# Moving the low-part weight subtraction from GpSimd to the vector engine and re-pacing the convolution taps

A Trainium2 kernel in Tile, reviewed for correctness before it was run.

## The reference

~~~python
import jax, jax.numpy as jnp
from jax import lax
import numpy as np
D_MODEL = 1024
BATCH = 1
SEQ = 1024
DEPTH = 1
DEC_BATCH = 1
DEC_SEQ = 64
PAST_LEN = 512
CHUNK = 64
N_META = 16
HEAD_DIM = 64
D_ATT = D_MODEL // 2
D_CONV = D_MODEL - D_ATT
N_HEADS = D_ATT // HEAD_DIM
N_KV = 2
GROUP = N_HEADS // N_KV
KV_DIM = N_KV * HEAD_DIM
WINDOW = 128
BAND_CHUNKS = -(-WINDOW // CHUNK) + 1
CONV_W = 31
RMS_EPS = 1e-6
LN_EPS = 1e-5
ATTN_SCALE = HEAD_DIM ** -0.5
SPLIT_IDX = [D_ATT, D_ATT + KV_DIM, D_ATT + 2 * KV_DIM, 2 * D_ATT + 2 * KV_DIM,
             2 * D_ATT + 2 * KV_DIM + 2 * D_CONV]
D_IN = 2 * D_ATT + 2 * KV_DIM + 3 * D_CONV
kernel_name = "hymba_swa_sink_conformer_conv_stream_step"
def _rms(x, g):
    xf = x.astype(jnp.float32)
    y = xf * lax.rsqrt(jnp.mean(xf * xf, axis=-1, keepdims=True) + RMS_EPS)
    return (y * g.astype(jnp.float32)).astype(x.dtype)
def _layernorm(x, g, b):
    xf = x.astype(jnp.float32)
    mu = jnp.mean(xf, axis=-1, keepdims=True)
    xc = xf - mu
    y = xc * lax.rsqrt(jnp.mean(xc * xc, axis=-1, keepdims=True) + LN_EPS)
    return (y * g.astype(jnp.float32) + b.astype(jnp.float32)).astype(x.dtype)
def _alibi_slopes():
    h = jnp.arange(1, N_HEADS + 1, dtype=jnp.float32)
    return (2.0 ** (-8.0 * h / N_HEADS)).reshape(N_KV, GROUP)
def _split(z):
    lead = z.shape[:-1]
    q, k, v, ga, glu, gb = jnp.split(z, SPLIT_IDX, axis=-1)
    q = q.reshape(lead + (N_KV, GROUP, HEAD_DIM))
    k = k.reshape(lead + (N_KV, HEAD_DIM))
    v = v.reshape(lead + (N_KV, HEAD_DIM))
    a, b = jnp.split(glu, 2, axis=-1)
    u = a * jax.nn.sigmoid(b)
    return q, k, v, ga, u, gb
def _sink_attention(q, k, v, bias, sinks):
    s = jnp.einsum('bnqkgd,bnjkd->bnkgqj', q, k).astype(jnp.float32) * ATTN_SCALE + bias
    sink = sinks.astype(jnp.float32).reshape(N_KV, GROUP, 1, 1)
    m = jnp.maximum(jnp.max(s, axis=-1, keepdims=True), sink)
    e = jnp.exp(s - m)
    p = e / (jnp.sum(e, axis=-1, keepdims=True) + jnp.exp(sink - m))
    return jnp.einsum('bnkgqj,bnjkd->bnqkgd', p.astype(v.dtype), v)
def _prompt_attention(q, k, v, mk, mv, sinks):
    b, s = q.shape[0], q.shape[1]
    nc = s // CHUNK
    qc = q.reshape(b, nc, CHUNK, N_KV, GROUP, HEAD_DIM)
    def band(t, mt):
        tc = t.reshape(b, nc, CHUNK, N_KV, HEAD_DIM)
        tp = jnp.concatenate(
            [jnp.zeros((b, BAND_CHUNKS - 1, CHUNK, N_KV, HEAD_DIM), t.dtype), tc], axis=1)
        rows = [tp[:, j:j + nc] for j in range(BAND_CHUNKS)]
        meta = jnp.broadcast_to(mt, (b, nc, N_META, N_KV, HEAD_DIM))
        return jnp.concatenate([meta] + rows, axis=2)
    kb = band(k, mk)
    vb = band(v, mv)
    span = BAND_CHUNKS * CHUNK
    qi = jnp.arange(CHUNK)
    kj = jnp.arange(span)
    dist = jnp.abs(qi[:, None] + (BAND_CHUNKS - 1) * CHUNK - kj[None, :]).astype(jnp.float32)
    alibi = -_alibi_slopes()[:, :, None, None] * dist
    key_chunk = jnp.arange(nc)[:, None] - (BAND_CHUNKS - 1) + kj[None, :] // CHUNK
    band_bias = jnp.where((key_chunk >= 0)[:, None, None, None, :], alibi, -jnp.inf)
    bias = jnp.concatenate(
        [jnp.zeros((nc, N_KV, GROUP, CHUNK, N_META), jnp.float32), band_bias], axis=-1)
    out = _sink_attention(qc, kb, vb, bias[None], sinks)
    return out.reshape(b, s, D_ATT)
def _sample_attention(q, k, v, mk, mv, ck, cv, sinks):
    b, t = q.shape[0], q.shape[1]
    rows = ck.shape[1]
    def keys(new, cache, mt):
        meta = jnp.broadcast_to(mt, (b, N_META, N_KV, HEAD_DIM))
        return jnp.concatenate([meta, cache, new], axis=1)[:, None]
    qpos = jnp.arange(t)
    kpos = jnp.arange(rows + t) - rows
    dist = jnp.abs(qpos[:, None] - kpos[None, :]).astype(jnp.float32)
    alibi = -_alibi_slopes()[:, :, None, None] * dist
    bias = jnp.concatenate(
        [jnp.zeros((N_KV, GROUP, t, N_META), jnp.float32), alibi], axis=-1)
    out = _sink_attention(q[:, None], keys(k, ck, mk), keys(v, cv, mv), bias[None, None], sinks)
    return out.reshape(b, t, D_ATT)
def _dwconv(x, w):
    return lax.conv_general_dilated(
        x, w[:, None, :].astype(x.dtype), window_strides=(1,), padding='VALID',
        dimension_numbers=('NWC', 'WIO', 'NWC'), feature_group_count=x.shape[-1])
def _conv_branch(u, left, conv_w, ln_g, ln_b, w_pw):
    h = _dwconv(jnp.concatenate([left, u], axis=1), conv_w)
    h = jax.nn.silu(_layernorm(h, ln_g, ln_b))
    return h @ w_pw
def _merge(att, ga, conv, gb, g_att, g_conv, w_out, g_post):
    y = jnp.concatenate([_rms(att, g_att) * jax.nn.silu(ga),
                         _rms(conv, g_conv) * jax.nn.silu(gb)], axis=-1) @ w_out
    return _rms(y, g_post)
def setup_inputs(seed: int = 0) -> dict:
    key = jax.random.key(seed)
    ks = jax.random.split(key, 18)
    rows = min(WINDOW, PAST_LEN)
    f32 = jnp.float32
    nrm = lambda k, shp: jax.random.normal(k, shp, f32)
    return {
        "x_prompt": nrm(ks[0], (BATCH, SEQ, D_MODEL)),
        "x_sample": nrm(ks[1], (DEC_BATCH, DEC_SEQ, D_MODEL)),
        "cache_k": nrm(ks[2], (DEPTH, DEC_BATCH, rows, N_KV, HEAD_DIM)),
        "cache_v": nrm(ks[3], (DEPTH, DEC_BATCH, rows, N_KV, HEAD_DIM)),
        "state_conv": 0.5 * nrm(ks[4], (DEPTH, DEC_BATCH, CONV_W - 1, D_CONV)),
        "meta_tokens": nrm(ks[5], (N_META, D_MODEL)),
        "g_pre": 1.0 + 0.05 * nrm(ks[6], (DEPTH, D_MODEL)),
        "w_in": nrm(ks[7], (DEPTH, D_MODEL, D_IN)) * D_MODEL ** -0.5,
        "sinks": 0.5 * nrm(ks[8], (DEPTH, N_HEADS)),
        "g_att": 1.0 + 0.05 * nrm(ks[9], (DEPTH, D_ATT)),
        "conv_w": nrm(ks[10], (DEPTH, CONV_W, D_CONV)) * CONV_W ** -0.5,
        "ln_g": 1.0 + 0.05 * nrm(ks[11], (DEPTH, D_CONV)),
        "ln_b": 0.02 * nrm(ks[12], (DEPTH, D_CONV)),
        "w_pw": nrm(ks[13], (DEPTH, D_CONV, D_CONV)) * D_CONV ** -0.5,
        "g_conv": 1.0 + 0.05 * nrm(ks[14], (DEPTH, D_CONV)),
        "w_out": nrm(ks[15], (DEPTH, D_ATT + D_CONV, D_MODEL)) * (D_ATT + D_CONV) ** -0.5,
        "g_post": 1.0 + 0.05 * nrm(ks[16], (DEPTH, D_MODEL)),
    }
def reference(x_prompt, x_sample, cache_k, cache_v, state_conv, meta_tokens, g_pre, w_in,
              sinks, g_att, conv_w, ln_g, ln_b, w_pw, g_conv, w_out, g_post):
    h_p = x_prompt
    h_s = x_sample
    mh = meta_tokens
    b_p = x_prompt.shape[0]
    nk_p, nv_p, nc_p, nk_s, nv_s, nc_s = [], [], [], [], [], []
    for l in range(DEPTH):
        mq, mk, mv, mga, mu, mgb = _split(_rms(mh, g_pre[l]) @ w_in[l])
        meta_left = jnp.concatenate(
            [jnp.zeros((max(CONV_W - 1 - N_META, 0), D_CONV), mu.dtype), mu[-(CONV_W - 1):]], axis=0)
        q, k, v, ga, u, gb = _split(_rms(h_p, g_pre[l]) @ w_in[l])
        att = _prompt_attention(q, k, v, mk, mv, sinks[l])
        conv = _conv_branch(u, jnp.broadcast_to(meta_left, (b_p, CONV_W - 1, D_CONV)),
                            conv_w[l], ln_g[l], ln_b[l], w_pw[l])
        h_p = h_p + _merge(att, ga, conv, gb, g_att[l], g_conv[l], w_out[l], g_post[l])
        nk_p.append(k[:, -WINDOW:])
        nv_p.append(v[:, -WINDOW:])
        nc_p.append(u[:, -(CONV_W - 1):])
        rows = cache_k.shape[2]
        qs, ks_, vs, gas, us, gbs = _split(_rms(h_s, g_pre[l]) @ w_in[l])
        att_s = _sample_attention(qs, ks_, vs, mk, mv, cache_k[l], cache_v[l], sinks[l])
        conv_s = _conv_branch(us, state_conv[l], conv_w[l], ln_g[l], ln_b[l], w_pw[l])
        h_s = h_s + _merge(att_s, gas, conv_s, gbs, g_att[l], g_conv[l], w_out[l], g_post[l])
        nk_s.append(jnp.concatenate([cache_k[l], ks_], axis=1)[:, -rows:])
        nv_s.append(jnp.concatenate([cache_v[l], vs], axis=1)[:, -rows:])
        nc_s.append(jnp.concatenate([state_conv[l], us], axis=1)[:, -(CONV_W - 1):])
        if l + 1 < DEPTH:
            m_att = _sink_attention(mq[None, None], mk[None, None], mv[None, None],
                                    jnp.zeros((1, 1, N_KV, GROUP, N_META, N_META), jnp.float32),
                                    sinks[l])[0, 0].reshape(N_META, D_ATT)
            m_conv = _conv_branch(mu[None], jnp.zeros((1, CONV_W - 1, D_CONV), mu.dtype),
                                  conv_w[l], ln_g[l], ln_b[l], w_pw[l])[0]
            mh = mh + _merge(m_att, mga, m_conv, mgb, g_att[l], g_conv[l], w_out[l], g_post[l])
    new_k_prompt = jnp.stack(nk_p, axis=0)
    new_v_prompt = jnp.stack(nv_p, axis=0)
    new_conv_prompt = jnp.stack(nc_p, axis=0)
    new_k_sample = jnp.stack(nk_s, axis=0)
    new_v_sample = jnp.stack(nv_s, axis=0)
    new_conv_sample = jnp.stack(nc_s, axis=0)
    return (h_p, h_s, new_k_prompt, new_v_prompt, new_conv_prompt,
            new_k_sample, new_v_sample, new_conv_sample)
_drawn_inputs = setup_inputs
def setup_inputs(seed=0):
    import zlib
    import numpy as np
    out = dict(_drawn_inputs(seed))
    spreads = {}
    factors = {'sinks': 8.0, 'ln_b': 5.586}
    for name, (base, spread) in spreads.items():
        noise = np.random.default_rng([zlib.crc32(name.encode()), seed]).standard_normal(out[name].shape)
        drawn = base * np.exp(spread * noise) if base else spread * noise
        out[name] = __import__('jax').numpy.asarray(drawn.astype(out[name].dtype))
    for name, factor in factors.items():
        out[name] = (out[name] * factor).astype(out[name].dtype)
    return out
~~~

## The kernel before

This version passed the check below.

Parts that the change does not touch are left out, as marked.

~~~python
from contextlib import ExitStack, contextmanager
import numpy as np
import concourse.bass as bass
import concourse.tile as tile
from concourse import mybir
from concourse.masks import make_identity
from concourse._compat import with_exitstack
F32 = mybir.dt.float32
F32R = mybir.dt.float32r
AF = mybir.ActivationFunctionType
ALU = mybir.AluOpType
P = 128
D = 1024
SEQ = 1024
DEC = 64
META = 16
NTOK = SEQ + DEC + META
NQ = SEQ + DEC
KT = D // P
HD = 64
NH = 8
W = 31
LEFT = W - 1
UW = LEFT + SEQ + LEFT + DEC
HW = UW - LEFT
SOFF = SEQ + LEFT
CH = ((0, 384), (384, 768), (768, NTOK))
LNC = ((0, 280), (280, 560), (560, 840), (840, HW))
LNR = ((0, 384), (384, 768), (768, HW))
NCHUNK = SEQ // HD
NKEY = 192 + META + 1
RMS_EPS = 1e-6
LN_EPS = 1e-5
QT, AT, BT, GAT, GBT = 0, 4, 8, 12, 16
KM, VM = 20, 21
PW = 22
WORDER = [AT, BT, AT + 1, BT + 1, KM, AT + 2, BT + 2, VM, AT + 3, BT + 3] + [
    QT, QT + 1, QT + 2, QT + 3, GBT, GBT + 1, GBT + 2, GAT, GBT + 3, GAT + 1, GAT + 2, GAT + 3, PW, PW + 1]
@with_exitstack
def layer_kernel(ctx: ExitStack, tc: tile.TileContext, x, x_fm, w_in, w_pw, w_out, vec, g_post,
# ... lines 41 to 51 left out
    class Engine:
        def __init__(self, engine):
            self.engine = engine
        def __getattr__(self, name):
# ... lines 56 to 59 left out
            return call
    act, dve, pool = Engine(nc.scalar), Engine(nc.vector), Engine(nc.gpsimd)
    def mm(*a, **k):
        return tc.keep_in_program_order(nc.tensor.matmul(*a, **k))
    def tp(*a, **k):
        return tc.keep_in_program_order(nc.tensor.transpose(*a, **k))
    const = ctx.enter_context(tc.tile_pool(name="const", bufs=1))
    bigp = ctx.enter_context(tc.tile_pool(name="bigp", bufs=1))
    wp = ctx.enter_context(tc.tile_pool(name="wp", bufs=2))
    m4 = ctx.enter_context(tc.tile_pool(name="m4", bufs=2))
    sm = ctx.enter_context(tc.tile_pool(name="sm", bufs=2))
    psum = ctx.enter_context(tc.tile_pool(name="psum", bufs=1, space=bass.MemoryType.PSUM))
    def ps_tile(tag, bufs, name):
        return psum.tile([P, 512], F32, tag=tag, bufs=bufs, name=name)
# ... lines 74 to 76 left out
        return ps_tile("mm", 3, name)
    def qtile(name, shape, dt=F32):
        return sm.tile(list(shape), dt, tag="qb", bufs=1, name=name)
    def any_ps(i, name):
        return ps_tile(*(("mm", 3), ("s", 2), ("pt", 2))[i % 3], name)
    def slot(tag, name, shape=(P, 1152), dt=F32):
        return m4.tile(list(shape), dt, tag=tag, bufs=4 if tag == "B" else 2, name=name)
    URG = -100000
    ident = const.tile([P, P], F32, name="ident")
    make_identity(nc, ident)
    ones_m = const.tile([P, P], F32, name="ones_m")
    dve.memset(ones_m, 1.0 / 512.0)
    mhalf = const.tile([P, 1], F32, name="mhalf")
    dve.memset(mhalf, -0.5)
    zero = const.tile([P, 1], F32, name="zero")
    dve.memset(zero, 0.0)
    warm = const.tile([P, 1], F32, name="warm")
    act.activation(warm, mhalf, AF.Sigmoid)
    vt = const.tile([P, 28 + 4 * W], F32, name="vec_t")
    bias = const.tile([P, 4, NKEY], F32, name="bias")
    kwh = [[const.tile([P, NKEY + 1], F32R, name=f"kwh{i}_{g}") for g in range(2)] for i in range(2)]
    kwl = [const.tile([P, NKEY + 1], F32R, name=f"kwl{i}") for i in range(2)]
    vB = [const.tile([P, P], F32, name=f"vB{i}") for i in range(2)]
    kTb = sm.tile([P, NTOK], F32, tag="kT", bufs=1, name="kTb")
    vtok = sm.tile([P, 9, P], F32, tag="vT", bufs=1, name="vtok")
    H = const.tile([P, 4, HW], F32, name="H")
    sqc = const.tile([P, HW], F32, name="sqc")
    ra = const.tile([P, 9], F32, name="ra")
    rc = const.tile([P, 9], F32, name="rc")
    g_pre = vt[:, 0:8]
    g_ac = vt[:, 8:16]
    ln_g = vt[:, 16:20]
    ln_b = vt[:, 20:24]
    snk = vt[:, 24:28]
    def conv_w(i, j):
        return vt[:, 28 + i * W + j:29 + i * W + j]
    raws = {}
    halves = {}
    pre = {}
    def load_raw(p, parts=((0, KT),)):
        if p < len(WORDER) and (p not in raws or parts[0][0]):
            m = WORDER[p]
            src = w_in[m] if m < PW else w_pw[m - PW]
            if not parts[0][0]:
                raws[p] = wp.tile([P, KT, P], F32, tag="wraw", bufs=2, name=f"wraw{m}") if p != 2 else None
            for a, b in parts:
                if p == 2:
                    dst = halves[a] = sm.tile([P, 4, P], F32, tag="asq", bufs=2, name=f"wraw{m}_{a}")
                else:
                    dst = raws[p][:, a:b]
                nc.sync.dma_start(dst, src[:, a * P:b * P].rearrange("p (k c) -> p k c", c=P))
    def split_w(p, on_dve=False, dst=None, a=0, b=KT):
        m = WORDER[p]
        load_raw(p)
        if not a:
            pre[m] = dst or (wp.tile([P, KT, P], F32R, tag="whi", name=f"whi{m}"),
                             wp.tile([P, KT, P], F32R, tag="wlo", name=f"wlo{m}"))
        hi, lo = pre[m]
        raw, hi, lo = halves[a] if p == 2 else raws[p][:, a:b], hi[:, a:b], lo[:, a:b]
        if on_dve:
            dve.tensor_copy(hi, raw)
        else:
            act.activation(hi, raw, AF.Copy)
        pool.tensor_tensor(out=lo, in0=raw, in1=hi.bitcast(F32), op=ALU.subtract)
    def ahead(mi, n):
        p = WORDER.index(mi)
        if n == 0:
            load_raw(p + 2)
        if n == (0 if AT <= mi < BT else 2 if BT <= mi < GAT else 1):
            split_w(p + 1)
    KG = ((0, 3), (3, 6), (6, KT))
    xT = []
    xg = {}
    rbc = {}
    hoff = ((0, 0), (1344, 1344), (0, 384))
    rx = {}
    diag = {}
    Hflat = H.rearrange("p a b -> p (a b)")
    def width(n):
        return CH[n][1] - CH[n][0]
    def load_x(n, g):
        w = width(n)
        a, b = KG[g]
        if g == 0:
            xT.append(bigp.tile([P, KT, 2, w], F32R, tag=f"big{n}", name=f"xT{n}"))
        t = slot(("T", "P", "B")[g], f"x{n}_{g}") if n < 2 else (kTb, vtok.rearrange("p t c -> p (t c)"), sqc)[g]
        xg[n, g] = t[:, :(b - a) * w].rearrange("p (k t) -> p k t", t=w)
        o = KT * CH[n][0]
        keep(nc.sync.dma_start(xg[n, g], x_fm[:, o + a * w:o + b * w].rearrange("p (k t) -> p k t", t=w)))
    def split_x(n, k):
        hi_x(n, k)
        lo_x(n, k)
    def hi_x(n, k):
        src = xg[n, k // 3][:, k % 3]
        hi = xT[n][:, k, 0, :]
        act.activation(hi, src, AF.Copy, scale=g_pre[:, k:k + 1])
    def lo_x(n, k):
        src = xg[n, k // 3][:, k % 3]
        hi, lo = xT[n][:, k, 0, :], xT[n][:, k, 1, :]
        dve.scalar_tensor_tensor(out=lo, in0=src, scalar=g_pre[:, k:k + 1], in1=hi.bitcast(F32),
                                 op0=ALU.mult, op1=ALU.subtract)
    def rstd_of(dst, ss, r, n):
        dve.tensor_scalar(out=ss[:r, 0:1], in0=ss[:r, 0:1], scalar1=1.0 / n, scalar2=RMS_EPS,
                                op0=ALU.mult, op1=ALU.add)
        pool.tensor_tensor(out=dst[:r], in0=ss[:r, 0:1], in1=mhalf[:r], op=ALU.pow)
    def sq_of(n, k):
        w = width(n)
        o = hoff[n][k // 4] + k * w
        return Hflat[:, o:o + w]
    def square_x(n, g):
        w = width(n)
        a, b = KG[g]
        for k0, k1 in ((a, b),) if n < 2 or g != 1 else ((a, a + 1), (a + 1, b)):
            o = hoff[n][k0 // 4]
            act.activation(Hflat[:, o + k0 * w:o + k1 * w],
                           xg[n, g][:, k0 - a:k1 - a].rearrange("p k t -> p (k t)"), AF.Square)
    def pair_x():
        pool.tensor_tensor(out=sq_of(0, 6), in0=sq_of(0, 6), in1=sq_of(0, 7), op=ALU.add)
    def sum_x(n):
        w = width(n)
        for h in (4, 2, 1):
            o = hoff[n][h // 4] + h * w
            pool.tensor_tensor(out=Hflat[:, :h * w], in0=Hflat[:, :h * w], in1=Hflat[:, o:o + h * w], op=ALU.add)
    def renorm(g):
        a, b = KG[g]
        xf = xg[0, g]
        for k in range(a, b):
            act.activation(xf[:, k - a], xf[:, k - a], AF.Copy, scale=g_pre[:, k:k + 1])
        pool.tensor_tensor(out=xf, in0=xf, in1=rbc[0].unsqueeze(1).broadcast_to([P, b - a, 384]), op=ALU.mult)
    def resplit(g):
        a, b = KG[g]
        xf = xg[0, g]
        hi, lo = xT[0][:, a:b, 0, :], xT[0][:, a:b, 1, :]
        act.activation(hi, xf, AF.Copy)
        pool.tensor_tensor(out=lo, in0=xf, in1=hi.bitcast(F32), op=ALU.subtract)
    def add_x(n, g):
        a, b = KG[g]
        if n == 0:
            b = min(b, 7)
        for k in range(max(a, 1), b):
            dve.tensor_tensor(out=sq_of(n, 0), in0=sq_of(n, 0), in1=sq_of(n, k), op=ALU.add)
    def x_tiles(n):
        w = width(n)
        return [(j, o, min(P, w - o)) for j, o in enumerate(range(0, w, P))]
    def stat_x(n):
        ps = ps_tile("pt", 2, f"xs{n}")
        r = rx[n] = sm.tile([P, 4], F32, tag="rln", bufs=2, name=f"rx{n}")
        dve.memset(r, 1.0)
        for j, o, w in x_tiles(n):
            mm(ps[:w, 2 * j:2 * j + 2], lhsT=sq_of(n, 0)[:, o:o + w], rhs=ones_m[:, 0:2], start=True, stop=True)
        for j, o, w in x_tiles(n):
            dve.tensor_scalar(out=r[:w, j:j + 1], in0=ps[:w, 2 * j:2 * j + 1], scalar1=512.0 / D,
                              scalar2=RMS_EPS, op0=ALU.mult, op1=ALU.add)
        pool.tensor_tensor(out=r[:, :3], in0=r[:, :3], in1=mhalf.broadcast_to([P, 3]), op=ALU.pow)
    def diag_x(n):
        r = rx[n]
        diag[n] = sm.tile([P, 384], F32, tag="gate", bufs=7, name=f"xd{n}")
        for j, o, w in x_tiles(n):
            dve.tensor_scalar(out=diag[n][:, o:o + w], in0=ident[:, :w], scalar1=r[:, j:j + 1],
                              scalar2=512.0, op0=ALU.mult, op1=ALU.mult)
    def bcast_x(n):
        w = width(n)
        ps = ps_tile("pt", 2, f"xr{n}")
        mm(ps[:, :w], lhsT=ones_m, rhs=diag[n][:, :w], start=True, stop=True)
        rbc[n] = ps[:, :w]
        if n == 0:
            rbc[n] = sm.tile([P, 384], F32, tag="gate", bufs=7, name="rbc")
            act.activation(rbc[n], ps[:, :w], AF.Copy)
    def scale_x(n, g):
        a, b = KG[g]
        dve.tensor_tensor(out=xg[n, g], in0=xg[n, g],
                          in1=rbc[n].unsqueeze(1).broadcast_to([P, b - a, width(n)]), op=ALU.mult)
    KS = [(k, s) for k in range(KT) for s in range(3)]
    SK = [(k, s) for k in range(KT) for s in range(2)] + [(k, 2) for k in range(KT)]
    HK = [(k, s) for k in range(KT) for s in (0, 2, 1)]
    def unit(mi, n, done, seq=None, ps=None):
        c0, c1 = CH[n]
        if mi not in (KM, VM) and not (AT <= mi < GAT):
            c1 = min(c1, NQ)
        wd = c1 - c0
        box = []
        first = seq is not None
        seq = seq or (KS if n else SK)
        def step(k, s):
            def go():
                if not box:
                    box.append(ps_tile(ps, 2, f"g{mi}_{n}") if ps else mm_ps(f"g{mi}_{n}"))
                    if not first:
                        ahead(mi, n)
                hi, lo = pre[mi]
                lw, part = ((hi, 0), (hi, 1), (lo, 0))[s]
                mm(box[0][:, :wd], lhsT=lw[:, k, :], rhs=xT[n][:, k, part, :wd],
                   start=((k, s) == seq[0]), stop=((k, s) == seq[-1]))
                if (k, s) == seq[-1]:
                    with prio(URG):
                        done(box[0], n, c0, c1)
            return go
        return [step(k, s) for k, s in seq]
    queue = []
    taps = []
    pace = [8.6, 0]
    def tick():
        if taps:
            pace[1] += 1
            if pace[1] >= pace[0]:
                pace[1] -= pace[0]
                f, j = taps.pop(0)
                f(j)
    def fill(k):
        for _ in range(min(k, len(queue))):
            queue.pop(0)()
            tick()
    def drain():
        fill(len(queue))
    def ucols(c0, c1):
        out = []
        for a, b, off in ((0, SEQ, LEFT), (SEQ, NQ, 2 * LEFT), (NQ, NTOK, LEFT - NTOK)):
            s, e = max(c0, a), min(c1, b)
            if s < e:
                out.append((s, e, s + off))
        return out
    us = {}
    late = []
    def ab_units(i, seqs=(None,) * 3, ps=None):
        out = []
        pas = {}
        def start():
            us[i] = u = slot("B", f"u{i}")
            dve.memset(u[:, 0:LEFT - META], 0.0)
            nc.sync.dma_start(u[:, LEFT + SEQ:LEFT + SEQ + LEFT], stateT[:, i, :])
        def done_a(ps, n, c0, c1):
            if n == 0:
                start()
            pas[n] = ps
        def done_b(pb, n, c0, c1):
            if n or i > 1:
                sg = new_sg(n)
                act.activation(sg[:, :c1 - c0], pb[:, :c1 - c0], AF.Sigmoid)
                glu(sg, n, c0, c1)
                return
            box = []
            def first():
                sg = new_sg(n)
                box.append(sg)
                dve.tensor_tensor(out=sg, in0=pb[:, :384], in1=rbc[0], op=ALU.mult)
                act.activation(sg, sg, AF.Sigmoid)
            def second():
                dve.tensor_tensor(out=box[0], in0=box[0], in1=rbc[0], op=ALU.mult)
                glu(box[0], n, c0, c1)
            late.extend((first, second))
        def new_sg(n):
            return sm.tile([P, 384], F32, tag="gate", bufs=7, name=f"sg{i}_{n}")
        def glu(sg, n, c0, c1):
            u = us[i]
            for s, e, o in ucols(c0, c1):
                dve.tensor_tensor(out=u[:, o:o + e - s], in0=pas[n][:, s - c0:e - c0],
                                        in1=sg[:, s - c0:e - c0], op=ALU.mult)
            if n == 2:
                conv(i)
        for n in range(3):
            out.append((unit(AT + i, n, done_a, seqs[n], None if n else ps),
                        unit(BT + i, n, done_b, seqs[n], None if n else ps)))
        return out
    def conv_outs(i):
# ... lines 341 to 344 left out
        so = sm.tile([P, 2 * P], F32, tag="gate", bufs=7, name=f"uso{i}")
# ... lines 346 to 359 left out
    def gtile(name):
        return sm.tile([P, 384], F32, tag="gate", bufs=7, name=name)
# ... lines 362 to 369 left out
    def ln_mean(n):
# ... lines 371 to 375 left out
        dve.tensor_tensor(out=hc, in0=hc, in1=mu[:, :w].unsqueeze(1).broadcast_to([P, 4, w]),
                                op=ALU.subtract)
        v = sqc[:, a:b]
        act.activation(v, hc[:, 0], AF.Square)
        for i in range(1, 4):
            q = gtile(f"vq{n}_{i}")[:, :w]
            act.activation(q, hc[:, i], AF.Square)
            pool.tensor_tensor(out=v, in0=v, in1=q, op=ALU.add)
    def ln_tiles(n):
        a, b = LNR[n]
        return [(j, o, min(P, b - a - o)) for j, o in enumerate(range(0, b - a, P))]
    def ln_var(n):
        a, b = LNR[n]
        ps = mm_ps(f"var{n}")
        r = rln[n] = sm.tile([P, 4], F32, tag="rln", bufs=2, name=f"rln{n}")
# ... lines 391 to 396 left out
        nt = len(ln_tiles(n))
        pool.tensor_tensor(out=r[:, :nt], in0=r[:, :nt], in1=mhalf.broadcast_to([P, nt]), op=ALU.pow)
    def ln_diag(n):
        a, b = LNR[n]
# ... lines 401 to 416 left out
    def split_z(n):
# ... lines 418 to 422 left out
        dve.tensor_copy(zh[:, :, :w], hc)
        dve.tensor_tensor(out=zl[:, :, :w], in0=hc, in1=zh[:, :, :w].bitcast(F32), op=ALU.subtract)
        zs[n] = zh, zl
    def pointwise(n, m, wpw):
        a, b = LNC[n]
        w = b - a
        zh, zl = zs[n]
        hi, lo = wpw[m // 2]
        off = 4 * (m % 2)
        ps = any_ps(4 * n + m, f"pw{n}_{m}")
        for s, (lw, z) in enumerate(((hi, zh), (lo, zh), (hi, zl))):
            for k in range(4):
                mm(ps[:, :w], lhsT=lw[:, off + k, :], rhs=z[:, k, :w],
                   start=(k == 0 and s == 0), stop=(k == 3 and s == 2))
        with prio(URG):
# ... lines 438 to 440 left out
            else:
                t = sm.tile([P, 384], F32, tag="gate", bufs=7, name=f"csq{n}_{m}")
                act.activation(t[:, :w], ps[:, :w], AF.Square)
                pool.tensor_tensor(out=sqc[:, a:b], in0=sqc[:, a:b], in1=t[:, :w], op=ALU.add)
    def row_rstd(src, r, dst, name, ps):
        for o in range(0, P, r):
            mm(ps[o:o + r, 0:2], lhsT=src, rhs=ones_m[:, 0:2], start=True, stop=True)
        r = P
        t = sm.tile([P, 1], F32, tag="rr", bufs=2, name=name + "t")
        dve.tensor_scalar(out=t[:r], in0=ps[:r, 0:1], scalar1=RMS_EPS, scalar2=None,
                                op0=ALU.add)
        pool.tensor_tensor(out=dst[:r], in0=t[:r], in1=mhalf[:r], op=ALU.pow)
    asq = {}
    kb = HD + META
    att = {}
    kqs = {}
    def split_keys(i, src, a, b):
        for g in range(2):
# ... lines 459 to 461 left out
            act.activation(kwh[i][g][os, a:b], src[gs], AF.Copy)
            pool.tensor_tensor(out=kwl[i][gs, a:b], in0=src[gs], in1=kwh[i][g][gs, a:b].bitcast(F32),
                                    op=ALU.subtract)
    def att_prep(c, i):
        if c == NCHUNK:
            split_keys(i, kc, 0, P)
            split_keys(i, kTb[:, SEQ:NQ], P, 192)
        else:
            lo = max(0, P - HD * c)
            split_keys(i, kTb[:, c * HD - P + lo:c * HD + HD], lo, 192)
        qs = sm.tile([P, 2, 4, HD], F32R, tag="qs", bufs=2, name=f"qs{c}")
        for g in range(2):
            gs = slice(g * HD, (g + 1) * HD)
            os = slice((1 - g) * HD, (2 - g) * HD)
            act.activation(qs[gs, g], qb[gs, c], AF.Copy)
            pool.tensor_tensor(out=qs[os, g], in0=qb[gs, c], in1=qs[gs, g].bitcast(F32), op=ALU.subtract)
        kqs[c] = (kwh[i], kwl[i], qs)
    def att_scores(c):
        sample = c == NCHUNK
        lo = 0 if sample else max(0, P - HD * c)
        ka = P - lo
        t0 = c * HD
        kh, kl, qs = kqs.pop(c)
        sps = [ps_tile("s", 2, f"s{c}_{g}") for g in range(2)]
        for j in range(2):
            out = [sps[g][:, j * 256 + lo:j * 256 + NKEY + 1] for g in range(2)]
            qj = qs[:, :, 2 * j:2 * j + 2, :].rearrange("p g t q -> p g (t q)")
            for g in range(2):
                mm(out[g], lhsT=qj[:, g], rhs=kh[g][:, lo:], start=True, stop=False)
            for g in range(2):
                gs = slice(g * HD, (g + 1) * HD)
                mm(out[g], lhsT=qj[gs, g], rhs=kl[gs, lo:], start=False, stop=True)
        T = slot("T", f"T{c}", (P, 4, NKEY))
        st = sm.tile([P, 12], F32, tag="st", bufs=2, name=f"st{c}")
        att[c] = (sample, lo, ka, t0, T)
        for j in range(2):
            for g in range(2):
                i = 2 * g + j
                keep(dve.tensor_tensor_reduce(
                    out=T[:, i, lo:], in0=sps[g][:, j * 256 + lo:j * 256 + NKEY],
                    in1=bias[:, i, lo:], scale=-0.125, scalar=3.0e38, op0=ALU.add, op1=ALU.min,
                    accum_out=st[:, i:i + 1]))
        def exps():
            for i in (0, 2, 1, 3):
                act.activation(T[:, i, lo:], T[:, i, lo:], AF.Exp, scale=-1.0,
                               bias=st[:, i:i + 1], accum_out=st[:, 4 + i:5 + i])
        def norm():
            keep(dve.reciprocal(st[:, 8:12], st[:, 4:8]))
            for i in range(4):
                keep(dve.tensor_scalar(out=T[:, i, lo:], in0=T[:, i, lo:],
                                             scalar1=st[:, 8 + i:9 + i], scalar2=None, op0=ALU.mult))
        return exps, norm
    avs = {}
    def att_v(c, i):
# ... lines 516 to 524 left out
        else:
            va = sm.tile([P, P], F32, tag="va", bufs=2, name=f"va{c}")
# ... lines 527 to 529 left out
    def att_transpose(c):
        sample, lo, ka, t0, T = att[c]
        pt = slot("P", f"PT{c}", (P, 2, 512))
        if ka:
            pa = ps_tile("pt", 2, f"pa{c}")
            for i in range(4):
                tp(pa[:ka, i * P:(i + 1) * P], T[:, i, lo:P], ident)
            act.activation(pt[:ka, 0, :], pa[:ka, :], AF.Copy)
        pb = ps_tile("pt", 2, f"pb{c}")
# ... lines 539 to 545 left out
    def att_values(c):
        sample, lo, ka, t0, T, pt, va, vb = att[c]
        av = ps_tile("av", 1, f"av{c}")
        for part in range(2):
# ... lines 550 to 559 left out
        if Tt not in asq:
            asq[Tt] = sm.tile([P, 4, P], F32, tag="asq", bufs=2, name=f"asq{Tt}")
        o = (c % 2) * HD
        act.activation(asq[Tt][:, :, o:o + HD], qb[:, c], AF.Square)
        if c % 2 or sample:
            w = HD if sample else P
            s = asq[Tt]
            pool.tensor_tensor(out=s[:, 0:2, :w], in0=s[:, 0:2, :w], in1=s[:, 2:4, :w], op=ALU.add)
            pool.tensor_tensor(out=s[:, 0, :w], in0=s[:, 0, :w], in1=s[:, 1, :w], op=ALU.add)
    def att_stats(Tt):
        w = HD if Tt == 8 else P
# ... lines 571 to 589 left out
    (a0, b0), (a1, b1) = ([list(u) for u in zip(*ab_units(i, (SK, KS, KS) if i else (SK, HK, HK), (None, "s")[i]))]
                          for i in range(2))
    def run(*units, at={}):
        for i, fs in enumerate(zip(*units)):
            for f in at.get(i, ()):
                f()
            for f in fs:
                f()
                tick()
    def call(f, *a, **k):
        return lambda: f(*a, **k)
    def by(u, m):
        return [lambda fs=u[i:i + m]: [f() for f in fs] for i in range(0, len(u), m)]
    S, N, L, H_, L_ = split_x, scale_x, call, hi_x, lo_x
    run(by(a0[0][:2 * KT], 2), by(b0[0][:2 * KT], 2), at={
        0: [L(square_x, 0, 0)],
        1: [L(add_x, 0, 0), L(S, 0, 3), L(S, 0, 4)],
        2: [L(split_w, 0, a=4), L(S, 0, 5), L(split_w, 1, True, a=4)],
        4: [L(S, 0, 6), L(S, 0, 7), L(square_x, 0, 1)],
        5: [L(square_x, 0, 2), L(load_raw, 2, [h1, h2]), L(load_x, 1, 0),
            L(load_x, 1, 1), L(load_x, 1, 2), L(load_raw, 3, [h1, h2]), L(add_x, 0, 1)],
        6: [L(pair_x)],
        7: [L(split_w, 2, dst=(wq[:, 0], wq[:, 1]), b=4), L(add_x, 0, 2)]})
    run(a0[0][2 * KT:])
    for g in range(3):
        load_x(2, g)
    run(b0[0][2 * KT:], at={
        3: [L(stat_x, 0)], 4: [L(split_w, 2, a=4), L(square_x, 1, 0), L(add_x, 1, 0)], 6: [L(square_x, 1, 1)]})
    run(a1[0], at={
        2: [L(square_x, 1, 2), L(diag_x, 0)],
        3: [L(add_x, 1, 1)],
        8: [L(bcast_x, 0), L(add_x, 1, 2), L(split_w, 3, dst=(wq[:, 2], wq[:, 3]), b=4)] + [L(square_x, 2, g) for g in range(3)],
        21: [L(stat_x, 1), late.pop(0), L(split_w, 3, a=4)],
        22: [L(diag_x, 1), late.pop(0)]})
    load_raw(4)
    load_raw(5)
    run(b1[0], at={
        0: [L(sum_x, 2)],
        8: [L(bcast_x, 1), L(N, 1, 0), L(H_, 1, 0), L(H_, 1, 1), L(N, 1, 1), L(L_, 1, 0), L(L_, 1, 1)],
        16: [L(S, 1, 2)]})
    run(by(a0[1], 3), by(b0[1], 3), at={
        0: [L(S, 1, 3), L(H_, 1, 4), L(H_, 1, 5), L(N, 1, 2), L(L_, 1, 4), L(L_, 1, 5)],
        1: [L(H_, 1, 6), L(H_, 1, 7)], 3: [L(stat_x, 2), L(L_, 1, 6), L(L_, 1, 7)], 4: [L(diag_x, 2)],
        5: [L(bcast_x, 2), L(N, 2, 0), L(S, 2, 0), L(S, 2, 1), L(N, 2, 1)]})
    run(by(a0[2], 3), by(b0[2], 3), at={
        0: [L(S, 2, 2), L(S, 2, 3)], 1: [L(S, 2, 4), L(S, 2, 5), L(renorm, 0)],
        2: [L(N, 2, 2), L(S, 2, 6), L(S, 2, 7)], 5: late, 7: [L(resplit, 0), L(renorm, 1)]})
    run(a1[1], at={4: [L(split_w, 4)], 12: [L(resplit, 1), L(renorm, 2)]})
    run(b1[1])
    run(a1[2], at={8: [L(resplit, 2)]})
    run(b1[2])
    qb = qtile("qb", (P, NCHUNK + 1, 4, HD))
    keep(nc.sync.dma_start(bias, bias_in))
    for t in range(4):
        dve.tensor_scalar(out=bias[:, t, NKEY - 1:NKEY], in0=snk[:, t:t + 1], scalar1=8.0,
                                scalar2=None, op0=ALU.mult)
    kc = sm.tile([P, P], F32, tag="asq", bufs=2, name="kc")
    keep(nc.sync.dma_start(kc, cache_kT))
    vcache = sm.tile([P, P], F32, tag="va", bufs=2, name="vcache")
    keep(nc.sync.dma_start(vcache, cache_v))
    keep(nc.sync.dma_start(nk_s[0:64], cache_k[64:128]))
    keep(nc.sync.dma_start(nv_s[0:64], cache_v[64:128]))
    def add_ab(i):
        pace[0] = 8.9
        for ua, ub in ab_units(i):
            queue.extend(ua + ub)
    def add_kv(mi, dst):
        pace[0] = 8.8
        for n in range(3):
            queue.extend(unit(mi, n, lambda ps, n, c0, c1: act.activation(
                dst[:, c0:c1], ps[:, :c1 - c0], AF.Copy)))
    def add_q(t):
        for n in range(3):
            queue.extend(unit(QT + t, n, lambda ps, n, c0, c1: act.activation(
                qb[:, c0 // HD:c1 // HD, t, :], chunks(ps[:, :c1 - c0]), AF.Copy)))
    gbs = {}
    def add_gb(t):
        def done(ps, n, c0, c1):
            if n == 0:
                gbs[t] = slot("B", f"gb{t}")
                pool.memset(gbs[t][:, SEQ:SOFF], 0.0)
            for s, e, o in ((c0, min(c1, SEQ), c0), (max(c0, SEQ), c1, SOFF)):
                if s < e:
                    act.activation(gbs[t][:, o:o + e - s], ps[:, s - c0:e - c0], AF.Copy)
        for n in range(3):
            queue.extend(unit(GBT + t, n, done))
    gas = []
    dve.tensor_scalar(out=g_ac[:, 0:4], in0=g_ac[:, 0:4], scalar1=0.5, scalar2=None, op0=ALU.mult)
    def gate_att(ready):
        for g in [g for g in gas if all(c in ready for c in range(g[2] // HD, g[3] // HD))]:
            gas.remove(g)
            t, n, c0, c1, gt = g
            dst = qb[:, c0 // HD:c1 // HD, t, :]
            pool.tensor_tensor(out=dst, in0=dst, in1=chunks(gt[:, :c1 - c0]), op=ALU.mult)
    def add_ga(t):
        def done(ps, n, c0, c1):
            gt = sm.tile([P, 384], F32, tag="gate", bufs=7, name=f"ga{t}_{n}")
            gt = gt[:, :c1 - c0]
            act.activation(gt, ps[:, :c1 - c0], AF.Tanh, scale=0.5)
            dve.scalar_tensor_tensor(out=gt, in0=gt, scalar=1.0, in1=ps[:, :c1 - c0], op0=ALU.add, op1=ALU.mult)
            gas.append((t, n, c0, c1, gt))
        for n in range(3):
            queue.extend(unit(GAT + t, n, done))
    add_kv(KM, kTb)
    fill(24)
    conv_outs(0)
    fill(36)
    conv_outs(1)
    drain()
    add_ab(2)
    drain()
    vfm = slot("T", "vfm")
    add_kv(VM, vfm)
    fill(60)
    conv_outs(2)
    drain()
    add_ab(3)
    fill(24)
    for i in range(2):
        split_keys(i, kTb[:, NQ:NTOK], 192, 208)
        for t in kwh[i] + [kwl[i]]:
            pool.tensor_copy(t[:, 208:], zero.broadcast_to([P, 2]))
    for g in range(3):
        ps = ps_tile("pt", 2, f"vt{g}")
        for j in range(3):
            T = 3 * g + j
            r = P if T < 8 else NTOK - 8 * P
            tp(ps[:r, j * P:(j + 1) * P], vfm[:, T * P:T * P + r], ident)
        m = 3 if g < 2 else 2
        act.activation(vtok[:, 3 * g:3 * g + m], ps[:, :m * P].rearrange("p (t c) -> p t c", c=P), AF.Copy)
        if g == 2:
            act.activation(vtok[:r, 8], ps[:r, 2 * P:3 * P], AF.Copy)
    for i in range(2):
        act.activation(vB[i][64:64 + META], vtok[64:64 + META, 8], AF.Copy)
    ops_ = ps_tile("pt", 2, "ops")
    tp(ops_[:, 0:P], kTb[:, SEQ - P:SEQ], ident)
    tp(ops_[:HD, P:2 * P], kTb[:, SEQ:NQ], ident)
    so = slot("P", "kvo", (P, 2 * P))
    act.activation(so[:, 0:P], ops_[:, 0:P], AF.Copy)
    act.activation(so[:HD, P:], ops_[:HD, P:2 * P], AF.Copy)
    nc.sync.dma_start(nk_p, so[:, 0:P])
    nc.sync.dma_start(nk_s[64:128], so[:HD, P:])
    nc.sync.dma_start(nv_p, vtok[:, 7])
    nc.sync.dma_start(nv_s[64:128], vtok[:HD, 8])
    drain()
    pace[0] = 8.8
    for t in range(4):
        add_q(t)
    fill(60)
    conv_outs(3)
    drain()
    for add, t in ((add_gb, 0), (add_gb, 1), (add_gb, 2), (add_ga, 0), (add_gb, 3), (add_ga, 1),
                   (add_ga, 2), (add_ga, 3)):
        add(t)
    order = [NCHUNK] + list(range(NCHUNK))
    pace[0] = 12
    fill(8)
    att_prep(order[0], 0)
    att_v(order[0], 0)
    fill(16)
    L0, GATE, REST = 11, (12,14,16), 72
    for i in range(max(len(order) + 1, L0 + 7)):
        left = len(order) + 1 - i
        quota = (max(24, -(-(len(queue) - REST) // left)) if i else 48) if left > 0 else 26
        n = i - L0
        if i == 2:
            pace[0] = 7.5
        if i < len(order):
            exps, norm = att_scores(order[i])
        if i + 1 < len(order):
            att_prep(order[i + 1], (i + 1) % 2)
        fill((32 if i == 1 else 4) if left > 0 else 0)
        if 0 < i <= len(order):
            att_transpose(order[i - 1])
        if i < len(order):
            exps()
        if i in GATE:
            gate_att(order[:i - 1])
        fill(8 if left > 0 else 4)
        if n == 0:
            while taps:
                f, j = taps.pop(0)
                f(j)
        for step, at in ((ln_pre, (0,1,3)), (ln_diag, (2, 4, 6))):
            if n in at:
                step(at.index(n))
        if i < len(order):
            norm()
        fill(8 if left > 0 else 4)
        if 0 < i <= len(order):
            att_values(order[i - 1])
        if 0 < i < len(order):
            att_v(order[i], i % 2)
        if i == len(order):
            split_w(len(WORDER) - 1, on_dve=True, dst=[sm.tile([P, KT, P], F32R, tag=t, bufs=1, name=f"w1{t}")
                                          for t in ("kT", "vT")])
        if 3 <= i < len(order) + 3:
            c = order[i - 3]
            if c % 2 or c == NCHUNK:
                att_stats(c // 2)
        for step, d in ((ln_mean, 0), (ln_var, 1), (ln_scale, 2)):
            if n - d in (0, 2, 4):
                fill(2)
                step((n - d) // 2)
        fill((quota - 20 if left > 0 else 8) - (2 if 0 <= n <= 6 else 0))
    def gb_silu(i):
        act.activation(gbs[i][:, :HW], gbs[i][:, :HW], AF.Silu)
    WO = [4, 5, 6, 7, 0, 1, 2, 3]
    wo = {}
    wos = {}
    wraws = {}
    def wo_parts(i):
        if 3 * (i // 3) == i:
            n = min(3, KT - i)
            wo[i] = bigp.tile([P, n, 2, D], F32R, tag=f"big{i // 3}", name=f"wo{i}")
        k = WO[i]
        t = wo[3 * (i // 3)]
        wos[k] = (t[:, i % 3, 0, :], t[:, i % 3, 1, :])
    def wo_load(i):
        m = 2 if i in (2, 5) else 1
        wraws[i] = [wp.tile([P, D], F32, tag="wraw", bufs=2, name=f"woraw{i}") if m == 1 else
                    sm.tile([P, D // 2], F32, tag="qs", bufs=2, name=f"woraw{i}_{h}") for h in range(m)]
        for h, raw in enumerate(wraws[i]):
            nc.sync.dma_start(raw, w_out[WO[i], :, h * D // m:(h + 1) * D // m])
    def wo_hi(i):
        k = WO[i]
        wo_parts(i)
        m = len(wraws[i])
        for h, raw in enumerate(wraws[i]):
            hi = wos[k][0][:, h * D // m:(h + 1) * D // m]
            act.activation(hi, raw, AF.Copy, scale=g_ac[:, k:k + 1])
    def wo_lo(i):
        k = WO[i]
        m = len(wraws[i])
        for h, raw in enumerate(wraws[i]):
            hi, lo = (t[:, h * D // m:(h + 1) * D // m] for t in wos[k])
            dve.scalar_tensor_tensor(out=lo, in0=raw, scalar=g_ac[:, k:k + 1],
                                     in1=hi.bitcast(F32), op0=ALU.mult, op1=ALU.subtract)
        if i + 3 < KT:
            wo_load(i + 3)
# ... lines 830 to 843 left out
    def merge_hi(T):
        mh = wp.tile([P, KT, P], F32R, tag="whi", name=f"mh{T}")
        ml = wp.tile([P, KT, P], F32R, tag="wlo", name=f"ml{T}") if T < 8 else mh[:, :, HD:]
# ... lines 847 to 849 left out
    def merge_lo(T):
        for src, d, dl in merge_views(T):
            dve.tensor_tensor(out=dl, in0=src, in1=d.bitcast(F32), op=ALU.subtract)
    rcs = set()
    def rc_rstd(T):
# ... lines 855 to 898 left out
    for T in (0, 1, 8, 2, 3, 4, 5, 6, 7):
# ... lines 900 to 908 left out
        junk = sm.tile([P, 512], F32, tag="asq", bufs=2, name=f"yj{T}")
        ss = sm.tile([P, 6], F32, tag="yss", bufs=3, name=f"yss{T}")
# ... lines 911 to 945 left out
_OUTS = [(1024, 1024), (64, 1024), (128, 128), (128, 128), (30, 512),
         (128, 128), (128, 128), (30, 512)]
_SHAPES = [(1, 1024, 1024), (1, 64, 1024), (1, 1, 128, 2, 64), (1, 1, 128, 2, 64),
# ... lines 949 to 984 left out
_IN_NAMES = ["x", "x_fm", "w_in", "w_pw", "w_out", "vec", "g_post", "bias", "cache_kT", "cache_k",
             "cache_v", "stateT"]
def kernel(**inputs):
# ... lines 988 to 991 left out
    for name, a in zip(_IN_NAMES, _layout(inputs)):
        a = np.ascontiguousarray(a)
        arrays[f"in_{name}_dram"] = a
        args.append(nc.dram_tensor(f"in_{name}_dram", a.shape, mybir.dt.from_np(a.dtype),
                                   kind="ExternalInput").ap())
    for i, shape in enumerate(_OUTS):
        args.append(nc.dram_tensor(f"out_{i}_dram", shape, F32, kind="ExternalOutput").ap())
# ... lines 999 to 1003 left out
~~~

## The change

Each weight block is split into a rounded high part and a low remainder for float32r matmuls. The remainder is now formed on the vector engine, whose per-element rate for a two-input subtract is better than GpSimd's, so weight blocks are ready earlier. To make room there, the depthwise-convolution taps are emitted less often during the projections (one per about 9.8 matmuls instead of 8.8). They are emitted slightly more often at the start of the attention phase, so that they still finish before layer norm begins.

~~~diff
--- before.py
+++ after.py
@@ -136,9 +136,9 @@
         if on_dve:
             dve.tensor_copy(hi, raw)
         else:
             act.activation(hi, raw, AF.Copy)
-        pool.tensor_tensor(out=lo, in0=raw, in1=hi.bitcast(F32), op=ALU.subtract)
+        dve.tensor_tensor(out=lo, in0=raw, in1=hi.bitcast(F32), op=ALU.subtract)
     def ahead(mi, n):
         p = WORDER.index(mi)
         if n == 0:
             load_raw(p + 2)
@@ -273,9 +273,9 @@
             return go
         return [step(k, s) for k, s in seq]
     queue = []
     taps = []
-    pace = [8.6, 0]
+    pace = [9.6, 0]
     def tick():
         if taps:
             pace[1] += 1
             if pace[1] >= pace[0]:
@@ -649,13 +649,13 @@
     keep(nc.sync.dma_start(vcache, cache_v))
     keep(nc.sync.dma_start(nk_s[0:64], cache_k[64:128]))
     keep(nc.sync.dma_start(nv_s[0:64], cache_v[64:128]))
     def add_ab(i):
-        pace[0] = 8.9
+        pace[0] = 9.8
         for ua, ub in ab_units(i):
             queue.extend(ua + ub)
     def add_kv(mi, dst):
-        pace[0] = 8.8
+        pace[0] = 9.8
         for n in range(3):
             queue.extend(unit(mi, n, lambda ps, n, c0, c1: act.activation(
                 dst[:, c0:c1], ps[:, :c1 - c0], AF.Copy)))
     def add_q(t):
@@ -731,9 +731,9 @@
     nc.sync.dma_start(nk_s[64:128], so[:HD, P:])
     nc.sync.dma_start(nv_p, vtok[:, 7])
     nc.sync.dma_start(nv_s[64:128], vtok[:HD, 8])
     drain()
-    pace[0] = 8.8
+    pace[0] = 9.8
     for t in range(4):
         add_q(t)
     fill(60)
     conv_outs(3)
@@ -741,9 +741,9 @@
     for add, t in ((add_gb, 0), (add_gb, 1), (add_gb, 2), (add_ga, 0), (add_gb, 3), (add_ga, 1),
                    (add_ga, 2), (add_ga, 3)):
         add(t)
     order = [NCHUNK] + list(range(NCHUNK))
-    pace[0] = 12
+    pace[0] = 10
     fill(8)
     att_prep(order[0], 0)
     att_v(order[0], 0)
     fill(16)
~~~

## The check

The check is the build for the chip, then a run in the instruction-level simulator with its race detector on. The run must end, and the outputs must be finite and agree with the reference within bounds. The ways it can end:

A. it passes
B. a data race: two accesses to the same memory (SBUF, PSUM or DRAM) that nothing orders, a PSUM bank conflict among them
C. a semaphore race: a wait that different increments can meet, or an increment or clear that is not ordered with a wait and can change what the wait sees
D. deadlock or hang: instructions wait on each other for ever, whether the build finds the cycle, the simulator stops, or the run times out
E. NaN or inf turns up in an output or on the way
F. wrong values: finite, but they differ from the reference by more than the check allows
G. a read of memory that was never written or still holds another tile's data, or an access out of bounds
H. the build refuses the kernel: no space, an operand or instruction that the hardware rules do not allow, or a check of the builder such as low-precision accumulation
I. the chip stops the program with an error

## The review, before the run

**The moved subtract.** `dve.tensor_tensor(out=lo, in0=raw, in1=hi.bitcast(F32), op=ALU.subtract)` keeps its operands, shapes and dtypes. All three operands are SBUF tiles starting at partition 0, so the different-quadrant hazard of two SBUF inputs does not arise. Float32r output from a vector subtract is already used in `split_z` and `lo_x`.

The writer of `hi` is `act.activation(hi, raw, AF.Copy)`, or `dve.tensor_copy` where `on_dve` is set (block 1 and the last block). The readers, besides the subtract, are the matmuls of `unit` and `pointwise`. All go through tiles, so Tile derives the waits. The half-block path (`halves[a]`, [P,4,P]) still matches `hi[:, a:b]`. The arithmetic is the same fp32 subtract.

**Slots for the split weights.** `whi` and `wlo` keep two buffers and the same order of first writes. The last block, with its `kT` and `vT` destinations, is still split at `i == len(order)`. By then the last `att_prep` (i=15) and `att_v` (i=16) have been traced. No order changes here.

**Pacing.** The body of `conv` is not shown. The counts below take 31 taps per channel block, 124 in all.
- `conv(0)` is queued by the last step of `b0[2]`. About 97 ticks follow until the queue phase: 97/9.6 gives 10.1 taps.
- K, AB2, V, AB3 and Q give 72+144+72+144+288 = 720 ticks at 9.8, or 73.5 taps. About 83.6 are emitted before attention.
- Attention begins with 8+16, then 48 at i=0 and 54 at i=1: 126 ticks at 10, or 12.6 taps. Then pace 7.5 applies, with 24 ticks per trip.
- The remaining 27.8 taps need about 208 ticks, so the last tap falls near tick 334, in trip i=10.

`ln_pre(0)` runs at i=11 (`L0`). The loop `while taps:` before it empties any remainder in any case. No layer-norm read of `H` is traced ahead of a tap, so the values do not depend on the pace.

**Doubtful place: tag `B`.** It has four slots, first written in the order x0_2, x1_2, u0..u3, gb0..gb3. Therefore gb3 needs u3 released, and u3 is released only after its last tap.

The gb3 first write comes from the done step of its first unit, at attention tick 4·72+24 = 312, in trip i=9. The old pacing had emitted all 124 taps by then (about 93+10.5+24.8). The new pacing has emitted about 121, so roughly three u3 taps are traced after the gb3 write that must wait for them.

This is a cycle only if those taps wait for gb3:
- A tap needs u3, `H[:, 3]` and the vector engine.
- The release depends on every traced accessor, including the late ones, and a blocked memset does not stop other ready work that is not kept in order behind it.
- The visible `act` and `pool` calls in attention are not kept in order. The explicit `keep(dve...)` calls and the `prio(URG)` blocks imply that the engine wrapper does not pin everything.
- If the taps are themselves kept on the vector engine, they follow `norm` of trip 9, and the last one also follows `norm` of trip 10. Those need exps and score matmuls.
- The matmuls are in program order and could stall on PSUM tag `mm` (three buffers). With gb3_0 unevacuated, gb3_1 and gb3_2 still fit. The next queued unit to need a fourth buffer, ga1_0, starts after tick 360.
- The taps end near 334. Anything `ln_pre` takes comes after the explicit tap drain.

So there is no cycle, only a possible short stall. This place deserves the least trust, because the tap body and the wrapper are not visible.

The earlier `B` reuses are safe: u2's taps are complete by about tick 126, and gb2's first write is at 168.

**Rest.** PSUM banks, accumulation flags, DMAs and semaphores are untouched, and Tile generates all the semaphores. Vector and GpSimd port contention affects time only. `conv_outs` positions are unchanged. The `gate`, `asq`, `T` and `P` tags keep their order of first writes.

Chances: A 92%, B 1%, C 0.5%, D 3.5%, E 0.5%, F 1%, G 0.5%, H 0.8%, I 0.2%.

Forecast: A

## The result

The version deadlocked.

~~~text
DeadlockException: Deadlock detected!
Tile wraw15_2879 (needed by I-2880, InstDMACopy from kernel.py::127) is waiting for a slot of tag 'wraw' of pool 'wp' (bufs=2); all of that tag's slots are held by wraw13_2308, wraw14_2596.
Tile gb3_2686 (needed by I-2687, InstMemset from kernel.py::58) is waiting for a slot of tag 'B' of pool 'm4' (bufs=4); all of that tag's slots are held by gb0_1729, gb1_1887, gb2_2114, u3_1106.
Tile va13_3225 (needed by I-3226, InstDMACopy from kernel.py::527) is waiting for a slot of tag 'va' of pool 'sm' (bufs=2); all of that tag's slots are held by va11_3005, va9_2799.
Tile g19_2_2787 (needed by I-2788, InstMatmult from kernel.py::63) is waiting for a slot of tag 'mm' of pool 'psum' (bufs=3); all of that tag's slots are held by g19_0_2595, g19_1_2690, ra2_2707.
If the tiles on a line above must be live at the same time, raise bufs= for their tag or give some of them another tag.
  line 999, in kernel: with tile.TileContext(nc) as tc:
~~~

## Why

**The fault.** Slowing the taps moves the last few taps on `u3` past the point where `gb3` takes `u3`'s slot. With the engines' code order, the last three of those taps then wait behind work that waits for `gb3`. Tick counts below assume 31 taps per block (`conv_w(i, j)`, W = 31). The body of `conv` is not printed.

**The arithmetic.** `gb3` is created when unit g19_0 finishes. The queue order is gb0, gb1, gb2, ga0, gb3, so that is attention tick 4·72 + 24 = 312, in the third fill of trip i=9 (ticks 307 to 314).

- Old paces: 92 taps before attention, 11 in its first 126 ticks, and the other 21 at pace 7.5 end near tick 284. No access to `u3` follows the memset.
- New paces: 83 taps, then 13, leaving 28. Tap 120 precedes the memset. The last four fall near ticks 312 (just after the memset), 320, 327 and 335.

**Code order around tick 312.**
1. `pool.memset(gbs[t][:, SEQ:SOFF], 0.0)` needs a slot of tag `B`. The fourth slot is held by `u3`, which is freed only after all its taps.
2. `act.activation(gbs[t][:, o:o + e - s], ...)` evacuates g19_0 and needs that slot too.
3. Step 313 starts g19_1. `ahead` runs `split_w` for block 13, which is a ScalarE copy into `hi` followed by the moved `dve.tensor_tensor(out=lo, ...)`.
4. Later come the `att_stats` of trip 9 and the last three taps. The tap near tick 312 stands between 2 and 3.

If each engine keeps code order, ScalarE stops at line 2. The copy into `hi` is behind it, and VectorE stops at the subtract. The last three taps are behind that, and `u3` waits for them. This closes the cycle.

**The message fits.**
- `wraw13` is still held, so its split has not finished. `wraw15` waits for it.
- `ra2` is still held. Tile stats index 2 belongs to c=5, so trip i=9, after the stuck subtract. `row_rstd`, which `att_stats` probably calls (its body is left out), reads its PSUM tile on VectorE.
- `g19_2` starts at tick 337, in trip 10. g19_0 and g19_1 cannot be evacuated and `ra2` has the third `mm` bank. Matmuls are kept in program order, so TensorE stops there.
- `va13` belongs to trip 14 and waits on `va9`. The values of c=9 come in trip 11, behind g19_2.

The last two lines are consequences. They come after the last tap by this count.

**Which lines matter.** By this count the pace lines are the cause. The moved subtract shortens the cycle: it puts a wait for ScalarE on VectorE ahead of the last taps. Even without it, the tap near tick 335 comes after trip 10's `norm`. That needs `exps`, which are behind the gb3 evacuation on ScalarE. So restoring only the subtract would probably still deadlock (not run). With the old paces, the moved subtract closes no such cycle by this count (not run).

**Repair (not run).** Restore the five pace values. A smaller step is `pace[0] = 7.5` instead of `pace[0] = 10`, which ends the taps near tick 302. Either removes the late accessors and so the cycle. A fifth `B` buffer would also separate `gb3` from `u3`, but the space is not shown.

**Not settled.** The wrapper body (lines 56 to 59) and the tap's engine are left out. Program order on ScalarE and VectorE is inferred from the held tiles. If a tap ran on GpSimd, it would sit directly behind the memset.

## On a chip

The build stops, so no program reaches the chip. Had this instruction order been issued with these waits, it would hang there too: the Trainium skill's page "PSUM — Partial Sum Buffer" says the ScalarE, VectorE and GpSimdE queues are strict FIFO, so work behind a blocked instruction cannot overtake it. That the order is this one is inferred from the code and the tool message.

## The review in hindsight

The review found the right place: tag `B`, `gb3` after `u3`, with about three taps traced after the write. It then dismissed the cycle.

The first wrong step is "The visible `act` and `pool` calls in attention are not kept in order", an inference from `keep` and `prio` about a wrapper whose body is left out. The review did say that the wrapper is not visible, yet it kept a low chance for a deadlock.

The fallback branch was also cut short. "Those need exps and score matmuls" follows the score matmuls onto TensorE, but never follows `exps` onto ScalarE. There the code puts those of trip 10 after the evacuation into `gbs[3]`.

The changed line itself was not placed in that order. Under the slots of the split weights the review's "No order changes here" is right for the first writes, but the review does not go on to the engine queues: `ahead` with n == 1 runs `split_w` at tick 313, right after the memset. That puts a VectorE subtract, dependent on ScalarE, before the last taps. Both lines are printed.

"gb3_1 and gb3_2 still fit" overlooked that `att_stats` in trip 9 also needs a PSUM bank. The body of `att_stats` is left out and the bank is known from `ra2` in the message, so that detail could not be read before the run.

## What to carry to other kernels

When a change alters how often background work is emitted, recompute the trace position of its last access to each buffer. Compare it with the first write of the tile that reuses the slot. If any access of the old tile comes later in code, follow every engine's queue in order from the blocked write to that access, including evacuations and prefetch splits. Moving an instruction to another engine can add a wait to that queue even when its data and result stay the same.
